# A change to a kernel

A Trainium2 kernel in raw Bass. Each change is traced through the code before it is run; then its result is given, and at the end why.

## The inputs

From the reference program:

~~~python
D_MODEL = 1024
BATCH = 1
SEQ = 256
DEPTH = 2
DEC_BATCH = 8
DEC_SEQ = 1
PAST_LEN = 2048
PAGE_SIZE = 128
SSM_HEAD_DIM = 64
SSM_INNER = D_MODEL
SSM_HEADS = SSM_INNER // SSM_HEAD_DIM
SSM_GROUPS = 2
SSM_STATE = 128
CONV_WIDTH = 4
CONV_DIM = SSM_INNER + 2 * SSM_GROUPS * SSM_STATE
SSD_CHUNK = 128
CMLP_WIDTH = D_MODEL
CMLP_GROUPS = 8
CMLP_GROUP_DIM = CMLP_WIDTH // CMLP_GROUPS
CMLP_CHUNK = 128
FFN_DIM = 2816
N_EXPERTS = 8
TOP_K = 2
EPS = 1e-6
IN_SIZES = (SSM_INNER, CONV_DIM, SSM_HEADS, CMLP_WIDTH, CMLP_WIDTH, D_MODEL, D_MODEL)
IN_DIM = SSM_INNER + CONV_DIM + SSM_HEADS + 2 * CMLP_WIDTH + 2 * D_MODEL
kernel_name = 'hybrid_ssd_chunkmlp_moe_step'
~~~

The reference program's inputs, by name, type and shape:

~~~text
x_prompt: float32 [1, 256, 1024]
x_sample: float32 [8, 1, 1024]
state_ssm: float32 [2, 8, 16, 64, 128]
state_conv: float32 [2, 8, 3, 1536]
c_prompt: float32 [1, 1024]
c_sample: float32 [8, 1024]
w_mod: float32 [2, 1024, 6144]
b_mod: float32 [2, 6144]
mix_pre_g: float32 [2, 1024]
mix_post_g: float32 [2, 1024]
ffn_pre_g: float32 [2, 1024]
ffn_post_g: float32 [2, 1024]
w_in: float32 [2, 1024, 6672]
conv_w: float32 [2, 4, 1536]
conv_b: float32 [2, 1536]
dt_bias: float32 [2, 16]
a_log: float32 [2, 16]
d_skip: float32 [2, 16]
ssm_norm_g: float32 [2, 1024]
w_ssd_out: float32 [2, 1024, 1024]
cmlp_ln_g: float32 [2, 1024]
cmlp_ln_b: float32 [2, 1024]
w_spatial: float32 [2, 8, 128, 128]
b_spatial: float32 [2, 8, 128]
w_cmlp_out: float32 [2, 1024, 1024]
w_o: float32 [2, 1024, 1024]
ffn_wg: float32 [1, 1024, 2816]
ffn_wu: float32 [1, 1024, 2816]
ffn_wd: float32 [1, 2816, 1024]
router_w: float32 [1, 1024, 8]
router_b: float32 [1, 8]
exp_wg: float32 [1, 8, 1024, 2816]
exp_wu: float32 [1, 8, 1024, 2816]
exp_wd: float32 [1, 8, 2816, 1024]
~~~

## The kernel

This version passes the check below. Parts that the changes do not touch are left out, as marked.

~~~python
from contextlib import ExitStack
import concourse.bass as bass
from concourse import mybir
F32 = mybir.dt.float32
F32R = mybir.dt.float32r
ALU = mybir.AluOpType
ACT = mybir.ActivationFunctionType
AX = mybir.AxisListType
P = 128
# ... lines 10 to 17 stand in the diff
tok_turned tok_ready x_tok b_tok xdt_ready bt_ready cb_ready cbm_ready cumb_ready seg_ready ce_exp
last_ready wend_arg wend_ready mix_exp mix_ready ce_ready xw_ready y_part y_taken st_part st_ready
st_turned st_copied st_out
bc_turned bc_ready bc_spread s_in0 s_in1 s_new s_out0 s_out1 samp_used samp_done
# ... lines 22 to 27 left out
def hybrid_ssd_chunkmlp_moe_step(nc, A, O):
    D = A["x_prompt"].shape[2]
    S = A["x_prompt"].shape[1]
    B = A["x_sample"].shape[0]
    L = A["w_in"].shape[0]
    T = S + B
    KT = D // P
    H = A["a_log"].shape[1]
    HD = D // H
    NS = A["state_ssm"].shape[-1]
    CD = A["conv_w"].shape[2]
    CT = CD // P
    CK = A["conv_w"].shape[1]
    G = (CD - D) // (2 * NS)
    R = H // G
    F = A["ffn_wg"].shape[2]
    FT = F // P
    E = A["exp_wg"].shape[1]
    Q = 128
# ... lines 47 to 52 stand in the diff
    for name in ("u", "v", "ga", "gb"):
        IN_COL[name] = at
        at += D
    IN_CHUNKS = {"xbc": CD // CW, "z": D // CW, "u": D // CW, "v": D // CW, "ga": D // CW, "gb": D // CW}
    KG = [(k, min(KT, FT - k)) for k in range(0, FT, KT)]
    N0, Q0 = {}, {}
    n = q = 0
    def phase(key, chunks, groups):
        nonlocal n, q
# ... lines 62 to 69 stand in the diff
            phase((name, l), k, k)
        for name in ("ssd_out", "cmlp_out", "w_o"):
            phase((name, l), KT // MT, KT // MT)
        for e in range(1 if l % 2 == 0 else E):
            phase(("gu", l, e), 2 * FT // MT, 2 * FT // MT)
            phase(("wd", l, e), len(KG) * KT // MT, KT // MT)
    EN = 2 * FT // MT + len(KG) * KT // MT
    EQ = 2 * FT // MT + KT // MT
    ROWS = {}
    at = 0
    for name, rows in (("b_mod", 6 * KT), ("mix_pre_g", KT), ("mix_post_g", KT), ("ffn_pre_g", KT),
                       ("ffn_post_g", KT), ("conv_w", CK * CT), ("conv_b", CT), ("ssm_norm_g", KT),
                       ("cmlp_ln_g", KT), ("cmlp_ln_b", KT)):
        ROWS[name] = (at, rows)
        at += rows
    NROW = at
    RT = -(-NROW // P)
    assert ROWS["conv_b"][0] == P
    ctx = ExitStack()
# ... lines 89 to 97 stand in the diff
        xlo = sb("xlo", [P, KT, T], F32R)
        rs = sb("rs", [P, 2, T])
        ident = sb("ident", [P, P])
        ones = sb("ones", [P, P])
        tri = sb("tri", [P, P])
        earlier = sb("earlier", [P, E, E])
# ... lines 104 to 111 stand in the diff
        rw = sb("rw", [P, KT, E])
        rb = sb("rb", [1, E])
        spb = sb("spb", [KT, L, Q])
        w00 = sb("w00", [KT, L])
# ... lines 116 to 120 left out
        sgb = sb("sgb", [P, KT, T], F32, mixer)
# ... lines 122 to 141 left out
        ysm = sb("ysm", [P, KT, B], F32, mixer)
        tmp = sb("tmp", [P, CT, B], F32, mixer)
        diag = sb("diag", [KT, 2, KT], F32, mixer)
# ... lines 145 to 150 stand in the diff
        sg = sb("sg", [P, MT, T], F32, ffn)
        gu = sb("gu", [P, MT, T], F32, ffn)
        cbc = sb("cbc", [P, E, T], F32, ffn)
        lg = sb("lg", [P, 3, E], F32, ffn)
        cmp_ = sb("cmp_", [P, E, E], F32, ffn)
        eqm = sb("eqm", [P, E, E], F32, ffn)
        rank = sb("rank", [P, 3, E], F32, ffn)
        top = sb("top", [P, 3, 8], F32, ffn)
# ... lines 159 to 165 stand in the diff
        tail = ce[:, :, :].rearrange("p h q -> p (h q)")
        sring = ce[:, :, :].rearrange("p (s k) n -> p s k n", s=2)
        sprod = xw[:, :].rearrange("p (k n) -> p k n", k=KT)
        hst = mix[:, 0:KT, :]
        vtok = mix[:, :, :].rearrange("p (c g) q -> p c (g q)", c=NQ)
        wsp = ce[:, 0:KT, :]
        wT = xdt[:, :].rearrange("p (g q) -> p g q", g=KT)
        acc = ctx.enter_context(nc.psum_tensor("acc", [P, 4, 512], F32))
# ... lines 174 to 180 stand in the diff
        block = ctx.enter_context(nc.Block())
        def row(name, l, k=None):
            r0, rows = ROWS[name]
# ... lines 184 to 228 stand in the diff
            ins.then_inc(sem["w_used"], 1)
        def pe_phase(pe, key, count, hi, lo, cols, peel=0):
            n0, q0 = N0[key], Q0[key]
            def body(i):
                for c in range(2):
                    if not (isinstance(i, int) and q0 + c + 2 * i < 2):
                        pe.wait_ge(acc_free[(q0 + c) % 2], (q0 + c) // 2 + i)
                    products(pe, n0 + c + 2 * i, (n0 + c) % 2, (q0 + c) % 2, True, True, hi, lo, cols)
            loop(pe, count // 2, body, peel)
        def act_phase(act, key, count, epilogue=None, peel=0):
            n0, q0 = N0[key], Q0[key]
            def body(i):
                for c in range(2):
                    split_hi(act, n0 + c + 1, i)
                    if epilogue:
                        act.wait_ge(sem["w_used"], n0 + c + 1 + 2 * i)
                        pair = (q0 + c) % 2
                        epilogue(i, c, acc[:, 2 * pair:2 * pair + 2, 0:T]).then_inc(acc_free[pair], 1)
            loop(act, count // 2, body, peel)
        def dve_phase(dve, key, count, epilogue=None, peel=0, cols=T):
            n0, q0 = N0[key], Q0[key]
            def body(i):
                for c in range(2):
                    split_lo(dve, n0 + c + 1, i)
                    if epilogue:
                        dve.wait_ge(sem["w_used"], n0 + c + 1 + 2 * i)
                        pair = (q0 + c) % 2
                        epilogue(i, c, acc[:, 2 * pair:2 * pair + 2, 0:cols]).then_inc(acc_free[pair], 1)
            loop(dve, count // 2, body, peel)
        def xs(part):
            return lambda k: part[:, k, :]
# ... lines 260 to 266 stand in the diff
                load(sp, n, n % 2, H, A["w_in"][l].rearrange("(k p) m -> p k m", p=P)[:, :, D + CD:D + CD + H])
                for name in ("z", "u", "v", "ga", "gb"):
                    load_phase(sp, (name, l), A["w_in"][l], IN_COL[name], IN_CHUNKS[name])
                for name, w in (("ssd_out", A["w_ssd_out"]), ("cmlp_out", A["w_cmlp_out"]), ("w_o", A["w_o"])):
                    load_phase(sp, (name, l), w[l], 0, KT // MT)
                def expert(e, wg, wu, wd):
                    n0 = N0["gu", l, 0]
                    gv, uv = (w.rearrange("(k p) m -> p k m", p=P) for w in (wg, wu))
                    dv = wd.rearrange("(k p) m -> p k m", p=P)
                    def gates(i):
                        a = sp.snap(CW * i)
# ... lines 278 to 281 left out
                    n1 = N0["wd", l, 0]
# ... lines 283 to 291 left out
                if l % 2 == 0:
                    expert(0, A["ffn_wg"][l // 2], A["ffn_wu"][l // 2], A["ffn_wd"][l // 2])
                else:
                    with sp.Fori(0, E) as e:
                        expert(e, A["exp_wg"][l // 2, e], A["exp_wu"][l // 2, e], A["exp_wd"][l // 2, e])
        @block.gpsimd
        def _(pool):
            pool.wait_ge(sem["ctok_zero"], 1)
            pool.dma_start(ctok[0:1, :], A["c_prompt"]).then_inc(sem["c_in"], 16)
            pool.dma_start(ctok[1:1 + B, :], A["c_sample"]).then_inc(sem["c_in"], 16)
            pool.memset(ident[:, :], 0.0).then_inc(sem["ident_zero"], 1)
# ... lines 303 to 309 stand in the diff
                               pattern=[[1, P]], channel_multiplier=-1).then_inc(sem["consts"], 1)
            pool.affine_select(out=spread[:, :], in_=spread[:, :], compare_op=ALU.is_ge, fill=0.0, base=0,
                               pattern=[[1, D]], channel_multiplier=-HD).then_inc(sem["consts"], 1)
            pool.wait_ge(sem["consts"], 3)
            pool.affine_select(out=spread[:, :], in_=spread[:, :], compare_op=ALU.is_ge, fill=0.0, base=HD - 1,
# ... lines 315 to 320 stand in the diff
                           else A["vectors"][name][l].rearrange("(c p) -> c p", p=P))
                    c0 = (l * RT + r0 // P) * P
                    pool.dma_start(ptok[r0 % P:r0 % P + rows, c0:c0 + P], src).then_inc(sem["params_in"], 16)
            for l in range(L):
                pool.dma_start(stok[0:B * (CK - 1), l * CD:(l + 1) * CD],
                               A["state_conv"][l].rearrange("b k c -> (b k) c")).then_inc(sem["states_in"], 16)
            for c in range(NQ):
                pool.dma_start(xtok[:, c * D:(c + 1) * D], A["x_prompt"][0, c * Q:(c + 1) * Q, :]).then_inc(sem["x_in"], 16)
            pool.dma_start(xtok[0:B, NQ * D:(NQ + 1) * D], A["x_sample"][:, 0, :]).then_inc(sem["x_in"], 16)
            for k, v in enumerate((A["dt_bias"], A["a_log"], A["d_skip"])):
                pool.dma_start(headp[:, k, :], v.rearrange("l h -> h l"), allow_slow_non_contiguous=True).then_inc(sem["sp_in"], 16)
            pool.dma_start(spb[:, :, :], A["b_spatial"].rearrange("l g q -> g l q")).then_inc(sem["sp_in"], 16)
            for l in range(L):
                pool.dma_start(w00[:, l:l + 1], A["w_spatial"][l, :, 0, 0:1], allow_slow_non_contiguous=True).then_inc(sem["sp_in"], 16)
            pool.dma_start(rw[:, :, :], A["router_w"][0].rearrange("(k p) e -> p k e", p=P)).then_inc(sem["route_in"], 16)
            pool.dma_start(rb[:, :], A["router_b"]).then_inc(sem["route_in"], 16)
            pool.dma_start(O["conv_s"][:, :, 0:CK - 2, :], A["state_conv"][:, :, 1:CK - 1, :]).then_inc(sem["conv_keep"], 16)
            for l in range(L):
# ... lines 339 to 345 left out
                pool.wait_ge(sem["y_part"], (l + 1) * NQ)
# ... lines 347 to 360 left out
                pool.dma_start(wsp, A["w_spatial"][l].rearrange("g t s -> t g s")).then_inc(sem["w_sp_in"], 16)
# ... lines 362 to 366 left out
            pool.dma_start(O["y_s"][:, 0, :], xtok[0:B, NQ * D:(NQ + 1) * D]).then_inc(sem["y_out"], 16)
            pool.wait_ge(sem["y_out"], 16 * (NQ + 1))
            pool.wait_ge(sem["conv_keep"], 16)
            pool.wait_ge(sem["tail_out"], 32 * L)
            pool.wait_ge(sem["st_out"], 16 * L)
            for s in range(2):
                pool.wait_ge(s_out[s], 8 * L * B)
            pool.wait_ge(sem["vs_out"], 16 * L)
        @block.tensor
        def _(pe):
            def sum_tiles(v, src, out, k0=0, k1=KT):
                for k in range(k0, k1):
                    ins = pe.matmul(out, ones[:, :], src[:, k, :], start=k == k0, stop=k == k1 - 1)
                return ins
# ... lines 381 to 387 stand in the diff
            ins.then_inc(sem["c_turned"], 1)
            pe.wait_ge(sem["params_in"], 16 * L * len(ROWS))
            for l in range(L):
                for r in range(RT):
                    rows = min(P, NROW - r * P)
                    c0 = (l * RT + r) * P
                    ins = pe.transpose(ms[:, 1, l * NROW + r * P:l * NROW + r * P + rows], ptok[0:rows, c0:c0 + P],
                                       ident[0:rows, 0:rows])
            ins.then_inc(sem["params_turned"], 1)
            SR = B * (CK - 1)
            pe.wait_ge(sem["states_in"], 16 * L)
# ... lines 399 to 402 left out
            ins.then_inc(sem["state_turned"], 1)
            pe.wait_ge(sem["x_in"], 16 * (NQ + 1))
            pe.wait_ge(sem["state_ready"], 1)
            pe.wait_ge(sem["params_ready"], 1)
            pe.wait_ge(sem["c_lo"], 1)
            for c in range(NQ + 1):
                rows = Q if c < NQ else B
                if c >= 2:
                    pe.wait_ge(sem["x_ready"], c - 1)
                for k in range(KT):
                    bank = 2 * (c % 2) + k // 4
# ... lines 414 to 426 stand in the diff
                for name in ("z", "u", "v", "ga", "gb"):
                    pe_phase(pe, (name, l), IN_CHUNKS[name], xs(xhi), xs(xlo), T)
                for k in range(CT):
                    ins = pe.transpose(ms[0:CK - 1 + B, k // 4, (k % 4) * P:(k % 4 + 1) * P],
                                       xrawv[:, k, S:S + CK - 1 + B], ident[:, :])
# ... lines 432 to 480 left out
                pe.wait_ge(sem["st_ready"], (l + 1) * NQ)
                pe.wait_ge(sem["y_taken"], (l + 1) * NQ)
# ... lines 483 to 514 left out
                for c in range(NQ):
                    if c:
                        pe.wait_ge(sem["v_tok_ready"], l * NQ + c)
# ... lines 518 to 522 left out
                pe.wait_ge(sem["v_tok_ready"], (l + 1) * NQ)
# ... lines 524 to 562 left out
                def expert(e):
                    n0, q0 = N0["gu", l, 0], Q0["gu", l, 0]
                    def gates(i):
                        for c in range(2):
                            pe.wait_ge(acc_free[(q0 + c) % 2], (q0 + c) // 2 + i + EQ // 2 * e)
# ... lines 568 to 571 left out
                    n1, q1 = N0["wd", l, 0], Q0["wd", l, 0]
                    def downs(i):
                        for g in range(2):
                            pair = (q1 + g) % 2
                            pe.wait_ge(acc_free[pair], (q1 + g) // 2 + i + EQ // 2 * e)
                            for s, (k0, nk) in enumerate(KG):
                                pe.wait_ge(acc_free[(q0 + 1) % 2], (q0 + 1) // 2 + (k0 + nk) // MT + EQ // 2 * e)
# ... lines 579 to 590 left out
            pe.wait_ge(sem["x_ready"], 3 + 2 * L)
# ... lines 592 to 600 left out
        def _(act):
            def norm_sq(v, src):
                act.activation(hf[:, :, :], src[:, :, :], ACT.Square).then_inc(sem["sq_ready"], 1)
            def norm_rs(v):
                act.wait_ge(sem["inv_ready"], v)
                act.activation(rs[:, 0, :], rs[:, 0, :], ACT.Sqrt).then_inc(sem["rs_ready"], 1)
            def hi_of_x(v, src):
                act.activation(xhi[:, :, :], src[:, :, :], ACT.Copy).then_inc(sem["xs_hi"], 1)
# ... lines 609 to 624 stand in the diff
                hi_of_x(5 * l + 1, hf)
                S3 = CK - 1
                act_phase(act, ("xbc", l), IN_CHUNKS["xbc"], lambda i, c, banks: act.activation(
                    xrawv[:, bass.ds(4 * i + 2 * c, 2), S3:S3 + T], banks, ACT.Copy))
                split_hi(act, N0["dt", l] + 1, 0)
# ... lines 630 to 635 stand in the diff
                act.activation(tail[0:CK - 1 + B, 0:CD], msf[0:CK - 1 + B, 0:CD], ACT.Copy).then_inc(sem["tail_ready"], 1)
                act.wait_ge(sem["conv_done"], l + 1)
                act.activation(xc[:, :], xc[:, :], ACT.Silu).then_inc(sem["xc_ready"], 1)
                act.wait_ge(sem["dt_abs"], l + 1)
# ... lines 640 to 643 left out
                act.activation(spx[:, :, :], ms[:, 3, 0:KT * (2 * B + 1)].rearrange("p (k c) -> p k c", k=KT),
                               ACT.Copy).then_inc(sem["spread_copied"], 1)
                for c in range(NQ):
# ... lines 647 to 660 left out
                    if c == 0:
                        act.wait_ge(sem["st_part"], v + 1)
                        act.activation(hT[:, :], msf[:, 1024:2048], ACT.Copy).then_inc(sem["st_ready"], 1)
                act.wait_ge(sem["st_turned"], l + 1)
                act.activation(hst.rearrange("p k n -> p (k n)"), msf[:, 0:1024], ACT.Copy).then_inc(sem["st_copied"], 1)
                act.wait_ge(sem["bc_turned"], l + 1)
                act.activation(bct[:, :], ms[0:B, 2, :], ACT.Copy).then_inc(sem["bc_ready"], 1)
# ... lines 668 to 679 left out
                act.activation(xw[0:B, :], msf[0:B, 0:D], ACT.Copy).then_inc(sem["vs_copied"], 1)
                act.wait_ge(sem["st_out"], 16 * (l + 1))
                for c in range(NQ):
                    act.wait_ge(sem["v_tok"], l * NQ + c + 1)
                    act.activation(vtok[:, c, :], msf[:, 0:D], ACT.Copy).then_inc(sem["v_tok_ready"], 1)
# ... lines 685 to 688 left out
                act.wait_ge(sem["w_used"], N0["cmlp_out", l])
# ... lines 690 to 695 left out
                act.wait_ge(acc_free[0], Q0["gu", l, 0] // 2 + Q0["gu", l, 0] % 2)
                act.wait_ge(acc_free[1], Q0["gu", l, 0] // 2)
                norm_sq(4 * l + 2, zs)
                norm_rs(4 * l + 2)
                act.wait_ge(sem["x_ready"], 4 + 2 * l)
# ... lines 701 to 705 left out
                if l % 2:
# ... lines 707 to 710 left out
                    act.activation(comb[:, :], ms[0:E, 2, 0:T], ACT.Copy).then_inc(sem["combine_ready"], 1)
                    for e in range(E):
                        act.wait_ge(sem["combine_spread"], e + 1)
                        act.activation(cbc[:, e, :], ms[:, e % 4, 0:T], ACT.Copy).then_inc(sem["combine_spread_ready"], 1)
# ... lines 715 to 746 stand in the diff
                    with act.Fori(0, E - 1) as e:
                        expert(e, 1 + FT // MT, False)
                    expert(E - 1, 1 + FT // MT, True)
                act.wait_ge(acc_free[0], Q0["wd", l, 0] // 2 + (KT // MT // 2) + (EQ // 2 * (E - 1) if l % 2 else 0)
                            + (Q0["wd", l, 0] % 2))
                act.wait_ge(acc_free[1], Q0["wd", l, 0] // 2 + (KT // MT // 2) + (EQ // 2 * (E - 1) if l % 2 else 0))
                norm_sq(4 * l + 4, facc)
                norm_rs(4 * l + 4)
                if l < L - 1:
                    act.wait_ge(sem["x_ready"], 5 + 2 * l)
        @block.vector
        def _(dve):
# ... lines 759 to 774 left out
            def modulated(l, k, v, hv):
# ... lines 776 to 782 left out
                dve.tensor_tensor(hf[:, :, S:T], hf[:, :, S:T], sh[:, :, 1:1 + B], ALU.add).then_inc(sem["h_ready"], 1)
            def add_normed(l, k, v, src):
                norm_inv(v)
                dve.wait_ge(sem["rs_ready"], v)
                then(dve.tensor_tensor(src[:, :, :], src[:, :, :], bc(rs[:, 0, :], 1, [P, KT, T]), ALU.mult))
                g = mod[:, l, (3 * k + 2) * KT:(3 * k + 3) * KT, :]
                for t in range(KT):
                    dve.scalar_tensor_tensor(out=x[:, t, 0:S], in0=src[:, t, 0:S], scalar=g[:, t, 0:1],
                                             in1=x[:, t, 0:S], op0=ALU.mult, op1=ALU.add)
# ... lines 792 to 806 stand in the diff
            for c in range(NQ + 1):
                rows = Q if c < NQ else B
                dve.wait_ge(sem["x_turned"], c + 1)
                b0 = 2 * (c % 2)
# ... lines 811 to 824 stand in the diff
                    g = mod[:, l, (3 * k + 2) * KT:(3 * k + 3) * KT, :]
                    dve.scalar_tensor_tensor(out=sc, in0=sc, scalar=1.0, in1=bc(row(pre, l), 2, [P, KT, NC]),
                                             op0=ALU.add, op1=ALU.mult)
# ... lines 828 to 833 stand in the diff
                ins = dve.memset(xrawv[:, :, 0:CK - 1], 0.0)
                then(ins)
                dve_phase(dve, ("xbc", l), IN_CHUNKS["xbc"])
                n, q = N0["dt", l], Q0["dt", l]
                split_lo(dve, n + 1, 0)
                dve.wait_ge(sem["w_used"], n + 1)
                dve.tensor_scalar(dth[:, 1, :], acc[0:H, 2 * (q % 2), 0:T], headp[:, 0, l:l + 1], None, ALU.add) \
                    .then_inc(acc_free[q % 2], 1)
                for name in ("z", "u", "v", "ga", "gb"):
                    dve_phase(dve, (name, l), IN_CHUNKS[name])
                for k in range(CK):
                    for t in range(CT):
                        src = xrawv[:, t, k:k + S]
# ... lines 847 to 861 left out
                dve.tensor_tensor(xs_, xs_, bc(row("conv_b", l), 2, [P, CT, B]), ALU.add).then_inc(sem["conv_done"], 1)
# ... lines 863 to 883 left out
                for c in range(NQ):
# ... lines 885 to 890 left out
                    dve.tensor_tensor(xdt[:, :].rearrange("p (h d) -> p h d", h=H),
                                      msf[:, 0:D].rearrange("p (h d) -> p h d", h=H),
                                      bc(tokp[:, 1, :], 2, [P, H, HD]), ALU.mult).then_inc(sem["xdt_ready"], 1)
                    dve.wait_ge(sem["cb_ready"], v + 1)
                    dve.tensor_tensor(cbm[:, :, :], ms[:, 3, 0:G * Q].rearrange("p (g q) -> p g q", g=G),
                                      bc(tri[:, :], 1, [P, G, Q]), ALU.mult).then_inc(sem["cbm_ready"], 1)
                    dve.wait_ge(sem["cumb_ready"], v + 1)
                    last = ms[:, :, :].rearrange("p b (h q) -> p (b h) q", q=Q)[:, :, Q - 1]
                    then(dve.tensor_copy(lastc[:, :], last))
                    dve.tensor_tensor(wend[:, :], lastc[:, :], tokp[:, 0, :], ALU.subtract).then_inc(sem["wend_arg"], 1)
# ... lines 901 to 906 left out
                    dve.tensor_tensor(xw[:, :].rearrange("p (h d) -> p h d", h=H),
                                      xdt[:, :].rearrange("p (h d) -> p h d", h=H),
                                      bc(wend[:, :], 2, [P, H, HD]), ALU.mult).then_inc(sem["xw_ready"], 1)
# ... lines 910 to 928 left out
                    if c:
# ... lines 930 to 933 left out
                        dve.tensor_tensor(hT[:, :], hT[:, :], msf[:, 1024:2048], ALU.add).then_inc(sem["st_ready"], 1)
                then(dve.tensor_tensor(dtx[:, :, :], xcv[:, 0:KT, S:T], spx[:, :, B:2 * B], ALU.mult))
                for b in range(B):
# ... lines 937 to 950 left out
                    dve.tensor_tensor(Sb, Sb, sprod, ALU.add).then_inc(sem["s_new"], 1)
                    dve.wait_ge(sem["s_new"], l * B + b + 1)
                    then(dve.tensor_tensor(Pv, Sv, bcast(G), ALU.mult))
                    dve.tensor_reduce(ysm[:, :, b], sprod, AX.X, ALU.add).then_inc(sem["samp_used"], 1)
# ... lines 955 to 984 left out
                dve.wait_ge(sem["sp_in"], 16 * (4 + L))
# ... lines 986 to 989 left out
                dve.tensor_tensor(wT, msf[:, 1024:2048].rearrange("p (g q) -> p g q", g=KT),
                                  bc(tri[:, :], 1, [P, KT, Q]), ALU.mult).then_inc(sem["w_ready"], 1)
# ... lines 992 to 997 left out
                for c in range(NQ):
                    dve.wait_ge(sem["sp_out"], l * NQ + c + 1)
# ... lines 1000 to 1005 left out
                for p in range(2):
                    dve.wait_ge(acc_free[p], (Q0["w_o", l] + 1 - p) // 2)
                dve.tensor_tensor(hf[:, :, :], sga[:, :, :], sgb[:, :, :], ALU.add).then_inc(sem["merged"], 1)
# ... lines 1009 to 1011 left out
                dve.wait_ge(sem["x_ready"], 4 + 2 * l)
# ... lines 1013 to 1015 left out
                if l % 2:
# ... lines 1017 to 1033 left out
                    then(dve.tensor_reduce(rsum[:, :], rank[:, :, :], AX.X, ALU.add))
                    then(dve.reciprocal(rsum[:, :], rsum[:, :]))
                    dve.tensor_tensor(rank[:, :, :], rank[:, :, :], bc(rsum[:, :], 2, [P, 3, E]), ALU.mult) \
# ... lines 1037 to 1039 left out
                    dve.memset(facc[:, :, :], 0.0).then_inc(sem["gu_ready"], 1)
                    dve.wait_ge(sem["gu_ready"], 1)
                else:
                    then(dve.memset(facc[:, :, :], 0.0))
# ... lines 1044 to 1058 stand in the diff
                        if gated:
                            dve.tensor_tensor(sg[:, :, :], sg[:, :, :], cbc[:, bass.ds(e, 1), :].to_broadcast([P, MT, T]),
                                              ALU.mult).then_inc(sem["sg_ready"], 1)
                            dve.wait_ge(sem["sg_ready"], 1 + i + FT // MT * e)
                        dve.tensor_tensor(gu[:, :, :], sg[:, :, :], up, ALU.mult).then_inc(sem["gu_ready"], 1)
                        dve.wait_ge(sem["g_hi"], gb + 1 + i + FT // MT * e)
                        dve.tensor_tensor(glo[:, bass.ds(2 * i, 2), :], gu[:, :, :],
                                          ghi[:, bass.ds(2 * i, 2), :].bitcast(F32), ALU.subtract) \
                            .then_inc(acc_free[pair], 1)
                    with dve.Fori(0, FT // MT) as i:
                        gates(i)
                    n1, q1 = N0["wd", l, 0], Q0["wd", l, 0]
                    C = 2 * len(KG)
                    def downs(i, last=False):
                        for g in range(2):
# ... lines 1074 to 1080 stand in the diff
                            dve.tensor_tensor(f, f, acc[:, 2 * pair:2 * pair + 2, 0:T], ALU.add) \
                                .then_inc(acc_free[pair], 1)
                    if last:
                        downs(0)
                        downs(1, True)
                    else:
                        with dve.Fori(0, KT // MT // 2) as i:
# ... lines 1088 to 1095 left out
                dve.wait_ge(sem["x_ready"], 5 + 2 * l)
# ... lines 1097 to 1129 left out
~~~

## The check

Each version is built for the chip and then run in the instruction-level simulator with its race detector on. The run must end, and the outputs must be finite and agree with the reference within bounds. A version can fail by a data race, a semaphore race, a deadlock, NaN or inf, wrong values, a read of memory that it has not written, or a refusal by the build. The simulator fills memory that was never written with NaN and refuses most reads of bytes that still belong to an earlier tile. The race detector takes semaphore waits and drains, with what follows from them, as order. Queue order serves between TensorE's matmuls and transposes, except in the row-tile case below; on another engine it does not order a compute instruction's write after an earlier compute instruction's read, whatever the distance. It also counts as data races, when nothing orders them, two engines on one PSUM bank and 32-partition quadrant, reads included; two matmuls from different row tiles of one tiling mode into one bank and quadrant; and two Pool instructions in which different Q7 cores both read or both write the same 16 partitions, the cores being counted from each operand's start partition. A wait on an engine's compute instruction covers its earlier compute instructions. Most reads of SBUF or PSUM bytes last written under another tensor's name are refused, padding included.

## Change 1, to the kernel above

~~~diff
--- before.py
+++ after.py
@@ -10,8 +10,8 @@
 MT = 2
 CW = MT * P
 SEMAPHORES = """params_in ctok_zero c_in x_in states_in ident_zero consts ones_ready
-c_silu c_turned c_hi c_lo params_turned params_ready state_turned state_ready x_turned x_ready
-raw_full0 raw_full1 hi_ready lo_ready w_used acc_free0 acc_free1
+c_silu c_turned cst_zero c_hi c_lo mt_ready folded mod_added params_turned params_ready state_turned state_ready x_turned x_ready
+raw_full0 raw_full1 raw_full2 hi_ready lo_ready w_used acc_free0 acc_free1
 sq_ready ssq_ready inv_ready rs_ready h_ready xs_hi xs_lo mod_ready a_exp
 conv_done xc_ready tail_turned tail_ready tail_out
 dt_biased dt_abs dt_exp dt_ready a_scaled cum_ready samp_decay spread_ready spread_copied
@@ -47,6 +47,8 @@
     NQ = S // Q
     EPS = 1e-6
     NC = B + 2
+    CL = 32
+    R3 = 3
     assert D == 1024 and T % 2 == 0 and NS == P and 2 * HD == P and F % CW == 0 and NQ == 2 and B == E == 8
     IN_COL = {"xbc": D, "z": 0}
     at = D + CD + H
@@ -62,8 +64,8 @@
         N0[key], Q0[key] = n, q
         n += chunks
         q += groups
-    for l in range(L):
-        phase(("mod", l), 6 * KT // MT, 6 * KT // MT)
+    phase("mod", L * 6 * KT // MT, 0)
+    M3 = n // R3
     for l in range(L):
         for name in ("xbc", "dt", "z", "u", "v", "ga", "gb"):
             k = IN_CHUNKS.get(name, 1)
@@ -89,9 +91,9 @@
     with ctx:
         def sb(name, shape, dt=F32, where=ctx):
             return where.enter_context(nc.sbuf_tensor(name, shape, dt))
-        raw = sb("raw", [P, 2, KT, CW])
-        whi = sb("whi", [P, 2, KT, CW], F32R)
-        wlo = sb("wlo", [P, 2, KT, CW], F32R)
+        raw01 = sb("raw01", [P, 2, KT, CW])
+        whi01 = sb("whi01", [P, 2, KT, CW], F32R)
+        wlo01 = sb("wlo01", [P, 2, KT, CW], F32R)
         x = sb("x", [P, KT, T])
         hf = sb("hf", [P, KT, T])
         xhi = sb("xhi", [P, KT, T], F32R)
@@ -104,8 +106,7 @@
         spread = sb("spread", [H, D])
         PT = sb("PT", [P, L, NROW])
         mod = sb("mod", [P, L, 6 * KT, NC])
-        chi = sb("chi", [P, KT, NC], F32R)
-        clo = sb("clo", [P, KT, NC], F32R)
+        fold = sb("fold", [CL + NC, NC])
         stT = sb("stT", [P, L, CT, B * (CK - 1)])
         headp = sb("headp", [H, 3, L])
         expa = sb("expa", [H, L])
@@ -145,6 +146,10 @@
         spc = sb("spc", [P, 2, KT], F32, mixer)
         mixer.close()
         ffn = ExitStack()
+        raw2 = sb("raw2", [P, KT, CW], F32, ffn)
+        whi2 = sb("whi2", [P, KT, CW], F32R, ffn)
+        wlo2 = sb("wlo2", [P, KT, CW], F32R, ffn)
+        cst = sb("cst", [P, KT, P], F32R, ffn)
         ghi = sb("ghi", [P, FT, T], F32R, ffn)
         glo = sb("glo", [P, FT, T], F32R, ffn)
         facc = sb("facc", [P, KT, T], F32, ffn)
@@ -159,7 +164,13 @@
         rsum = sb("rsum", [P, 3], F32, ffn)
         comb = sb("comb", [E, T], F32, ffn)
         ffn.close()
+        raw = [raw01[:, 0], raw01[:, 1], raw2[:, :, :]]
+        whi = [whi01[:, 0], whi01[:, 1], whi2[:, :, :]]
+        wlo = [wlo01[:, 0], wlo01[:, 1], wlo2[:, :, :]]
         ctok = xdt
+        mtok = sgb[:, :, :].rearrange("p k t -> p (k t)")[:, 0:R3 * CW].rearrange("p (s c) -> p s c", s=R3)
+        bmod = sgb[:, :, :].rearrange("p k t -> p (k t)")[:, R3 * CW:R3 * CW + L * 6 * KT]
+        modf = mod[:, :, :, :].rearrange("p l r c -> p (l r) c")
         ptok = mix[:, :, :].rearrange("p h q -> p (h q)")
         stok = xc
         xtok = xraw
@@ -174,7 +185,7 @@
         ms = ctx.enter_context(nc.psum_tensor("ms", [P, 4, 512], F32))
         msf = ms[:, :, :].rearrange("p b n -> p (b n)")
         sem = {s: ctx.enter_context(nc.semaphore(s)) for s in SEMAPHORES}
-        raw_full = [sem["raw_full0"], sem["raw_full1"]]
+        raw_full = [sem["raw_full0"], sem["raw_full1"], sem["raw_full2"]]
         acc_free = [sem["acc_free0"], sem["acc_free1"]]
         s_in = [sem["s_in0"], sem["s_in1"]]
         s_out = [sem["s_out0"], sem["s_out1"]]
@@ -184,45 +195,44 @@
             return PT[:, l, r0:r0 + rows] if k is None else PT[:, l, r0 + k:r0 + k + 1]
         def bc(ap, axis, shape):
             return ap.unsqueeze(axis).to_broadcast(shape)
+        def later(i, n):
+            return not isinstance(i, int) or i >= n
         def loop(eng, count, body, peel=0):
             for i in range(peel):
                 body(i)
             if count > peel:
-                with eng.Fori(peel, count) as i:
-                    body(i)
+                with eng.Fori(0, count - peel) as i:
+                    body(i + peel)
         def load(sp, n, slot, dst_cols, src, nk=KT):
             sp.wait_ge(sem["lo_ready"], n - 1)
-            sp.dma_start(raw[:, slot, 0:nk, 0:dst_cols], src).then_inc(raw_full[slot], 16)
-        def load_phase(sp, key, w, col0, count, peel=0):
+            sp.dma_start(raw[slot][:, 0:nk, 0:dst_cols], src).then_inc(raw_full[slot], 16)
+        def landed(base):
+            return 16 * (M3 + (base - N0["xbc", 0]) // 2 + 1)
+        def load_phase(sp, key, w, col0, count):
             n0 = N0[key]
             wv = w.rearrange("(k p) m -> p k m", p=P)
             def body(i):
                 for c in range(2):
-                    a = col0 + CW * c + 2 * CW * i
-                    a = a if isinstance(i, int) else sp.snap(a)
-                    if isinstance(i, int) and n0 + c + 2 * i < 2:
-                        sp.dma_start(raw[:, c, :, :], wv[:, :, a:a + CW]).then_inc(raw_full[c], 16)
-                    else:
-                        load(sp, n0 + c + 2 * i, (n0 + c) % 2, CW, wv[:, :, bass.ds(a, CW)])
-            loop(sp, count // 2, body, peel)
-        def split_hi(act, base, i, step=2):
+                    a = sp.snap(col0 + CW * c + 2 * CW * i)
+                    load(sp, n0 + c + 2 * i, (n0 + c) % 2, CW, wv[:, :, bass.ds(a, CW)])
+            loop(sp, count // 2, body)
+        def split_hi(act, base, i, step=2, e=0):
             slot = base % 2
-            act.wait_ge(raw_full[slot], 16 * (base // 2 + 1) + 16 * (step // 2) * i)
-            if not (isinstance(i, int) and base + step * i < 2):
-                act.wait_ge(sem["w_used"], base - 1 + step * i)
-            act.activation(whi[:, slot, :, :], raw[:, slot, :, :], ACT.Copy).then_inc(sem["hi_ready"], 1)
-        def split_lo(dve, base, i, step=2):
+            act.wait_ge(raw_full[slot], landed(base) + 8 * step * i + 8 * EN * e)
+            act.wait_ge(sem["w_used"], base - 1 + step * i + EN * e)
+            act.activation(whi[slot], raw[slot], ACT.Copy).then_inc(sem["hi_ready"], 1)
+        def split_lo(dve, base, i, step=2, e=0):
             slot = base % 2
-            dve.wait_ge(sem["hi_ready"], base + 1 + step * i)
-            dve.tensor_tensor(wlo[:, slot, :, :], raw[:, slot, :, :], whi[:, slot, :, :].bitcast(F32),
-                              ALU.subtract).then_inc(sem["lo_ready"], 1)
+            dve.wait_ge(sem["hi_ready"], base + 1 + step * i + EN * e)
+            dve.tensor_tensor(wlo[slot], raw[slot], whi[slot].bitcast(F32), ALU.subtract) \
+                .then_inc(sem["lo_ready"], 1)
         def products(pe, n, slot, pair, first, last, hi, lo, cols, nk=KT, tiles=MT):
             pe.wait_ge(sem["lo_ready"], n + 1)
             for j in range(tiles):
                 out = acc[:, 2 * pair + j, 0:cols]
                 for k in range(nk):
-                    a = whi[:, slot, k, j * P:(j + 1) * P]
-                    b = wlo[:, slot, k, j * P:(j + 1) * P]
+                    a = whi[slot][:, k, j * P:(j + 1) * P]
+                    b = wlo[slot][:, k, j * P:(j + 1) * P]
                     pe.matmul(out, a, hi(k), start=first and k == 0, stop=False)
                     pe.matmul(out, a, lo(k), start=False, stop=False)
                     ins = pe.matmul(out, b, hi(k), start=False, stop=last and k == nk - 1)
@@ -260,7 +270,16 @@
         @block.sync
         def _(sp):
             for l in range(L):
-                load_phase(sp, ("mod", l), A["w_mod"][l], 0, 6 * KT // MT, peel=1 if l == 0 else 0)
+                wv = A["w_mod"][l].rearrange("(k p) m -> p k m", p=P)
+                per = 6 * KT // MT // R3
+                def body(i):
+                    for c in range(R3):
+                        a = sp.snap(R3 * CW * i + CW * c)
+                        if not (isinstance(i, int) and l == 0):
+                            sp.wait_ge(sem["lo_ready"], l * per * R3 + c - 2 + R3 * i)
+                        sp.dma_start(raw[c], wv[:, :, bass.ds(a, CW)]).then_inc(raw_full[c], 16)
+                loop(sp, per, body, 1 if l == 0 else 0)
+            sp.wait_ge(sem["lo_ready"], N0["xbc", 0])
             for l in range(L):
                 load_phase(sp, ("xbc", l), A["w_in"][l], IN_COL["xbc"], IN_CHUNKS["xbc"])
                 n = N0["dt", l]
@@ -303,7 +322,8 @@
             pool.memset(tri[:, :], 1.0).then_inc(sem["ident_zero"], 1)
             pool.memset(spread[:, :], 1.0).then_inc(sem["ident_zero"], 1)
             pool.memset(earlier[:, :, :], 1.0).then_inc(sem["ident_zero"], 1)
-            pool.wait_ge(sem["ident_zero"], 4)
+            pool.memset(fold[:, :], 0.0).then_inc(sem["ident_zero"], 1)
+            pool.wait_ge(sem["ident_zero"], 5)
             pool.affine_select(out=ident[:, :], in_=ident[:, :], compare_op=ALU.not_equal, fill=1.0, base=0,
                                pattern=[[-1, P]], channel_multiplier=1).then_inc(sem["consts"], 1)
             pool.affine_select(out=tri[:, :], in_=tri[:, :], compare_op=ALU.is_ge, fill=0.0, base=0,
@@ -315,6 +335,9 @@
                                pattern=[[-1, D]], channel_multiplier=HD).then_inc(sem["consts"], 1)
             pool.affine_select(out=earlier[:, :, :], in_=earlier[:, :, :], compare_op=ALU.is_gt, fill=0.0, base=0,
                                pattern=[[1, E], [-1, E]], channel_multiplier=0).then_inc(sem["consts"], 1)
+            pool.wait_ge(sem["consts"], 5)
+            pool.tensor_copy(fold[0:NC, :], ident[0:NC, 0:NC]).then_inc(sem["consts"], 1)
+            pool.tensor_copy(fold[CL:CL + NC, :], ident[CL:CL + NC, CL:CL + NC]).then_inc(sem["consts"], 1)
             for l in range(L):
                 for name, (r0, rows) in ROWS.items():
                     src = (A["conv_w"][l].rearrange("k (c p) -> (k c) p", p=P) if name == "conv_w"
@@ -381,7 +404,7 @@
             def norm(v):
                 pe.wait_ge(sem["sq_ready"], v)
                 sum_tiles(v, hf, ms[:, 0, 0:T]).then_inc(sem["ssq_ready"], 1)
-            pe.wait_ge(sem["consts"], 5)
+            pe.wait_ge(sem["consts"], 7)
             pe.wait_ge(sem["c_silu"], 1)
             for k in range(KT):
                 ins = pe.transpose(ms[:, 0, NC * k:NC * (k + 1)], ctok[0:NC, k * P:(k + 1) * P], ident[0:NC, 0:NC])
@@ -414,13 +437,32 @@
                     ins = pe.transpose(ms[:, bank, (k % 4) * P:(k % 4) * P + rows],
                                        xtok[0:rows, c * D + k * P:c * D + (k + 1) * P], ident[0:rows, 0:rows])
                 ins.then_inc(sem["x_turned"], 1)
-            for l in range(L):
-                pe_phase(pe, ("mod", l), 6 * KT // MT, lambda k: chi[:, k, :], lambda k: clo[:, k, :], NC,
-                         peel=1 if l == 0 else 0)
+            def fold_chunk(m, c):
+                pe.wait_ge(sem["mt_ready"], m + 1)
+                if not isinstance(m, int) or m >= R3:
+                    pe.wait_ge(sem["mod_added"], m - 2)
+                for j in range(MT):
+                    ins = pe.matmul(ms[:, c, j * NC:(j + 1) * NC], mtok[0:CL + NC, c, j * P:(j + 1) * P], fold[:, :],
+                                    start=True, stop=True)
+                ins.then_inc(sem["folded"], 1)
+            def mod_body(i):
+                for c in range(R3):
+                    pe.wait_ge(sem["lo_ready"], c + 1 + R3 * i)
+                    if later(i, 1):
+                        pe.wait_ge(sem["mt_ready"], c - 2 + R3 * i)
+                    for k in range(KT):
+                        pe.matmul(acc[:, c, 0:CW], cst[:, k, :], whi[c][:, k, :], start=k == 0, stop=False)
+                        ins = pe.matmul(acc[:, c, 0:CW], cst[:, k, :], wlo[c][:, k, :], start=False, stop=k == KT - 1)
+                    ins.then_inc(sem["w_used"], 1)
+                    if later(i, 1) or c >= 2:
+                        fold_chunk(R3 * i + c - 2, (c - 2) % R3)
+            loop(pe, N0["xbc", 0] // R3, mod_body, 2)
+            for m in (N0["xbc", 0] - 2, N0["xbc", 0] - 1):
+                fold_chunk(m, m % R3)
             for l in range(L):
                 norm(4 * l + 1)
                 pe.wait_ge(sem["xs_lo"], 5 * l + 1)
-                pe_phase(pe, ("xbc", l), IN_CHUNKS["xbc"], xs(xhi), xs(xlo), T)
+                pe_phase(pe, ("xbc", l), IN_CHUNKS["xbc"], xs(xhi), xs(xlo), T, peel=1 if l == 0 else 0)
                 n, q = N0["dt", l], Q0["dt", l]
                 pe.wait_ge(acc_free[q % 2], q // 2)
                 products(pe, n, n % 2, q % 2, True, True, xs(xhi), xs(xlo), T, tiles=1)
@@ -609,16 +651,39 @@
             act.wait_ge(sem["c_in"], 32)
             act.activation(ctok[0:NC, :], ctok[0:NC, :], ACT.Silu).then_inc(sem["c_silu"], 1)
             act.wait_ge(sem["c_turned"], 1)
-            act.activation(chi[:, :, :], ms[:, 0, 0:KT * NC].rearrange("p (k c) -> p k c", k=KT), ACT.Copy) \
+            act.wait_ge(sem["cst_zero"], 1)
+            act.activation(cst[:, :, 0:NC], ms[:, 0, 0:KT * NC].rearrange("p (k c) -> p k c", k=KT), ACT.Copy) \
                 .then_inc(sem["c_hi"], 1)
-            split_hi(act, 0, 0)
-            act_phase(act, ("mod", 0), 6 * KT // MT, peel=1)
-            act_phase(act, ("mod", 1), 6 * KT // MT)
+            def mod_rows(m, c):
+                act.wait_ge(sem["w_used"], m + 1)
+                if not isinstance(m, int) or m >= R3:
+                    act.wait_ge(sem["folded"], m - 2)
+                act.activation(mtok[0:CL + NC, c, :], acc[0:CL + NC, c, 0:CW], ACT.Copy).then_inc(sem["mt_ready"], 1)
+            NM = N0["xbc", 0]
+            def mod_body(i, last=False):
+                for c in range(R3):
+                    if not (last and c == R3 - 1):
+                        s = (c + 1) % R3
+                        act.wait_ge(raw_full[s], 16 * ((c + 1) // R3 + 1) + 16 * i)
+                        if later(i, 1) or c >= 2:
+                            act.wait_ge(sem["w_used"], c - 1 + R3 * i)
+                        act.activation(whi[s], raw[s], ACT.Copy).then_inc(sem["hi_ready"], 1)
+                    if later(i, 1) or c >= 1:
+                        mod_rows(R3 * i + c - 1, (c - 1) % R3)
+            act.wait_ge(raw_full[0], 16)
+            act.activation(whi[0], raw[0], ACT.Copy).then_inc(sem["hi_ready"], 1)
+            mod_body(0)
+            mod_body(1)
+            with act.Fori(0, NM // R3 - 3) as i:
+                mod_body(i + 2)
+            mod_body(NM // R3 - 1, True)
+            mod_rows(NM - 1, (NM - 1) % R3)
             act.wait_ge(sem["sp_in"], 16 * (4 + L))
             act.activation(expa[:, :], headp[:, 1, :], ACT.Exp).then_inc(sem["a_exp"], 1)
             for l in range(L):
                 if l == 0:
                     act.wait_ge(sem["x_ready"], 3)
+                    split_hi(act, N0["xbc", 0], 0)
                 norm_sq(4 * l + 1, x)
                 norm_rs(4 * l + 1)
                 act.wait_ge(sem["h_ready"], 2 * l + 1)
@@ -630,6 +695,7 @@
                 for name, dst, fn in (("z", zs, ACT.Silu), ("u", ub, ACT.Gelu_apprx_tanh),
                                       ("v", vb, ACT.Gelu_apprx_tanh), ("ga", sga, ACT.Sigmoid),
                                       ("gb", sgb, ACT.Sigmoid)):
+                    act.preload_act_table(fn)
                     act_phase(act, (name, l), IN_CHUNKS[name], lambda i, c, banks, dst=dst, fn=fn: act.activation(
                         dst[:, bass.ds(4 * i + 2 * c, 2), :], banks, fn))
                 act.wait_ge(sem["tail_turned"], l + 1)
@@ -715,32 +781,28 @@
                 def expert(e, pairs_before, last):
                     n0, q0 = N0["gu", l, 0], Q0["gu", l, 0]
                     def gates(i):
-                        split_hi_at(n0 + 1, i, e)
+                        split_hi(act, n0 + 1, i, 2, e)
                         act.wait_ge(sem["w_used"], n0 + 1 + 2 * i + EN * e)
                         act.wait_ge(sem["gu_ready"], pairs_before + i + FT // MT * e)
                         act.activation(sg[:, :, :], acc[:, 2 * (q0 % 2):2 * (q0 % 2) + 2, 0:T], ACT.Silu) \
                             .then_inc(acc_free[q0 % 2], 1)
-                        split_hi_at(n0 + 2, i, e)
+                        split_hi(act, n0 + 2, i, 2, e)
                         act.wait_ge(sem["gu_ready"], pairs_before + 1 + i + FT // MT * e)
                         act.activation(ghi[:, bass.ds(2 * i, 2), :], gu[:, :, :], ACT.Copy).then_inc(sem["g_hi"], 1)
-                    def split_hi_at(base, i, e, per=2):
-                        slot = base % 2
-                        act.wait_ge(raw_full[slot], 16 * (base // 2 + 1) + 8 * per * i + 8 * EN * e)
-                        act.wait_ge(sem["w_used"], base - 1 + per * i + EN * e)
-                        act.activation(whi[:, slot, :, :], raw[:, slot, :, :], ACT.Copy).then_inc(sem["hi_ready"], 1)
                     with act.Fori(0, FT // MT) as i:
                         gates(i)
                     n1 = N0["wd", l, 0]
                     C = 2 * len(KG)
                     def downs(i, last=False):
                         for c in range(C - (1 if last else 0)):
-                            split_hi_at(n1 + c + 1, i, e, C)
+                            split_hi(act, n1 + c + 1, i, C, e)
                     if last:
                         downs(0)
                         downs(1, True)
                     else:
                         with act.Fori(0, KT // MT // 2) as i:
                             downs(i)
+                act.preload_act_table(ACT.Silu)
                 if l % 2 == 0:
                     expert(0, 1, False)
                 else:
@@ -792,15 +854,17 @@
                 then(dve.tensor_tensor(src[:, :, S:T], src[:, :, S:T], g[:, :, 1:1 + B], ALU.mult))
                 dve.tensor_tensor(x[:, :, S:T], x[:, :, S:T], src[:, :, S:T], ALU.add).then_inc(sem["x_ready"], 1)
             dve.memset(ctok[0:NC, :], 0.0).then_inc(sem["ctok_zero"], 1)
+            dve.memset(cst[:, :, :].bitcast(F32), 0.0).then_inc(sem["cst_zero"], 1)
             then(dve.memset(ones[:, :], 1.0))
             dve.wait_ge(sem["c_hi"], 1)
-            dve.tensor_tensor(clo[:, :, :], ms[:, 0, 0:KT * NC].rearrange("p (k c) -> p k c", k=KT),
-                              chi[:, :, :].bitcast(F32), ALU.subtract).then_inc(sem["c_lo"], 1)
-            split_lo(dve, 0, 0)
+            dve.tensor_tensor(cst[:, :, CL:CL + NC], ms[:, 0, 0:KT * NC].rearrange("p (k c) -> p k c", k=KT),
+                              cst[:, :, 0:NC].bitcast(F32), ALU.subtract).then_inc(sem["c_lo"], 1)
             dve.wait_ge(sem["params_turned"], 1)
             dve.tensor_copy(PT[:, :, :].rearrange("p l r -> p (l r)"), ms[:, 1, 0:L * NROW]) \
                 .then_inc(sem["params_ready"], 1)
             dve.wait_ge(sem["params_ready"], 1)
+            b0 = ROWS["b_mod"][0]
+            dve.tensor_copy(bmod.rearrange("p (l r) -> p l r", l=L), PT[:, :, b0:b0 + 6 * KT])
             dve.wait_ge(sem["state_turned"], 1)
             dve.tensor_copy(stT[:, :, :, :].rearrange("p l c r -> p l (c r)"), ms[:, 2:4, 0:CT * B * (CK - 1)]) \
                 .then_inc(sem["state_ready"], 1)
@@ -811,14 +875,29 @@
                 dve.tensor_copy(x[:, :, c * Q:c * Q + rows].rearrange("p (b k) t -> p b k t", b=2),
                                 ms[:, b0:b0 + 2, :].rearrange("p b (k t) -> p b k t", t=P)[:, :, :, 0:rows]) \
                     .then_inc(sem["x_ready"], 1)
-            for l in range(L):
-                b0 = ROWS["b_mod"][0]
-                dve_phase(dve, ("mod", l), 6 * KT // MT, lambda i, c, banks, l=l: dve.tensor_tensor(
-                    mod[:, l, bass.ds(4 * i + 2 * c, 2), :], banks,
-                    bc(PT[:, l, bass.ds(4 * i + 2 * c + b0, 2)], 2, [P, MT, NC]), ALU.add),
-                    peel=1 if l == 0 else 0, cols=NC)
-            dve.wait_ge(acc_free[0], 6 * KT // MT * L // 2)
-            dve.wait_ge(acc_free[1], 6 * KT // MT * L // 2)
+            NM = N0["xbc", 0]
+            def mod_lo(m, s):
+                dve.wait_ge(sem["hi_ready"], m + 1)
+                dve.tensor_tensor(wlo[s], raw[s], whi[s].bitcast(F32), ALU.subtract).then_inc(sem["lo_ready"], 1)
+            def mod_add(m, s):
+                dve.wait_ge(sem["folded"], m + 1)
+                c0 = MT * m if isinstance(m, int) else dve.snap(MT * m)
+                dve.tensor_tensor(modf[:, bass.ds(c0, MT), :], ms[:, s, 0:MT * NC].rearrange("p (j c) -> p j c", j=MT),
+                                  bc(bmod[:, bass.ds(c0, MT)], 2, [P, MT, NC]), ALU.add).then_inc(sem["mod_added"], 1)
+            def mod_body(i, last=False):
+                for c in range(R3):
+                    if not (last and c == R3 - 1):
+                        mod_lo(R3 * i + c + 1, (c + 1) % R3)
+                    if later(i, 1):
+                        mod_add(R3 * i + c - R3, c)
+            mod_lo(0, 0)
+            mod_body(0)
+            with dve.Fori(0, NM // R3 - 2) as i:
+                mod_body(i + 1)
+            mod_body(NM // R3 - 1, True)
+            for m in range(NM - R3, NM):
+                mod_add(m, m % R3)
+            dve.wait_ge(sem["mod_added"], NM)
             for l in range(L):
                 for k, (pre, post) in enumerate((("mix_pre_g", "mix_post_g"), ("ffn_pre_g", "ffn_post_g"))):
                     sc = mod[:, l, (3 * k + 1) * KT:(3 * k + 2) * KT, :]
@@ -828,6 +907,7 @@
                     ins = dve.tensor_tensor(g, g, bc(row(post, l), 2, [P, KT, NC]), ALU.mult)
             ins.then_inc(sem["mod_ready"], 1)
             dve.wait_ge(sem["mod_ready"], 1)
+            split_lo(dve, N0["xbc", 0], 0)
             for l in range(L):
                 modulated(l, 0, 4 * l + 1, 2 * l + 1)
                 lo_of_x(5 * l + 1, hf)
@@ -1044,15 +1124,10 @@
                 def expert(e, gated, last):
                     n0, q0 = N0["gu", l, 0], Q0["gu", l, 0]
                     gb = 0 if l % 2 == 0 else FT // MT
-                    def split_at(base, i, per=2):
-                        slot = base % 2
-                        dve.wait_ge(sem["hi_ready"], base + 1 + per * i + EN * e)
-                        dve.tensor_tensor(wlo[:, slot, :, :], raw[:, slot, :, :], whi[:, slot, :, :].bitcast(F32),
-                                          ALU.subtract).then_inc(sem["lo_ready"], 1)
                     def gates(i):
-                        split_at(n0 + 1, i)
+                        split_lo(dve, n0 + 1, i, 2, e)
                         pair = (q0 + 1) % 2
-                        split_at(n0 + 2, i)
+                        split_lo(dve, n0 + 2, i, 2, e)
                         dve.wait_ge(sem["w_used"], n0 + 2 + 2 * i + EN * e)
                         dve.wait_ge(acc_free[q0 % 2], q0 // 2 + 1 + i + EQ // 2 * e)
                         up = acc[:, 2 * pair:2 * pair + 2, 0:T]
@@ -1074,7 +1149,7 @@
                             for s in range(len(KG)):
                                 c = g * len(KG) + s
                                 if not (last and c == C - 1):
-                                    split_at(n1 + c + 1, i, C)
+                                    split_lo(dve, n1 + c + 1, i, C, e)
                             dve.wait_ge(sem["w_used"], n1 + g * len(KG) + len(KG) + C * i + EN * e)
                             pair = (q1 + g) % 2
                             f = facc[:, bass.ds(4 * i + 2 * g, 2), :]
~~~

### Trace

1. Hunks in order.
- Semaphores: `cst_zero`, `mt_ready`, `folded`, `mod_added` and `raw_full2` are added.
- `CL=32`, `R3=3`. One phase "mod" of 48 chunks has 0 groups, so `M3=16`, `N0["xbc",0]=48` and `Q0["xbc",0]=0`.
- Rings: raw/whi/wlo become lists of three, the third in the ffn stack with `cst`. `fold` replaces chi/clo. `mtok` and `bmod` lie in sgb.
- Helpers: `loop` runs from 0 with `i + peel`; `landed` and merged `split_hi`/`split_lo`.
- SP: three-slot mod loads.
- Pool: memset and two copies for `fold`.
- PE: mod products into acc banks 0..2, folds into ms banks 0..2; `xbc` is peeled for layer 0.
- ACT: `cst`, `mod_rows`, a mod loop, an early `split_hi` of chunk 48, table preloads.
- DVE: `cst` zeroing, `bmod`, `mod_lo`, `mod_add`, an early `split_lo`; expert splits renamed.

2. SP loads. Chunk n waits `l * per * R3 + c - 2 + R3 * i` = n-2, with per = 8. Chunk 3 waits lo_ready>=1, chunk 24 waits 22, chunk 47 waits 45. The slot's former chunk n-3 is therefore split first, so each `raw_full[c]` has only one load in flight. The peeled trip calls `sp.snap` on a plain int; whether the builder takes that is not shown.

3. Hand-over to two slots. Each of slots 0 and 1 received 16 mod loads, so its count is 256. `landed(48)` = 16*(16+0+1) = 272 and `landed(49)` = 272 on slot 1, both right. Chunk 48 goes to raw slot 0 after `sp.wait_ge(sem["lo_ready"], N0["xbc", 0])`. `split_hi` waits w_used>=47, while slot 0's last user was chunk 45 (w_used 46). In the experts EN = 22+12 = 34, so 8*EN*e is 17 loads per slot per expert, as before.

4. `fold` on Pool. Its memset precedes `wait_ge(sem["ident_zero"], 5)`, and the copies follow `wait_ge(sem["consts"], 5)`, which covers all five selects. Do different Q7 cores collide? The copy to partitions 32..41 counts as core 0 by its start, while the memset used core 2 there. The ident_zero wait orders those writes, and the consts wait orders the reads of ident. Both copies use core 0. PE waits consts>=7. Closed.

5. `cst`. DVE zeroes it, ACT waits `cst_zero` and writes columns 0..9, and DVE waits `c_hi` and writes 32..41. PE waits `c_lo`. All 128 columns are written, so acc rows 10..31 are zeros and `mtok[0:42]` is finite. Row m plus row 32+m through `fold` gives hi plus lo. Values are right.

6. Space and aliases. The ffn stack grows by 3*8192+4096 = 28672 bytes over mixer tensors. sgb's offset depends on lines 116 to 120, which are left out, as does the new ffn extent against lines 122 to 141. Nothing printed shows a clash.

7. PE and ACT mod loops. Chunk n=3i+c writes acc bank c after mt_ready>=n-2, so `mod_rows(n-3)` has read it. PE then folds m=n-2 into ms bank m%3 after mt_ready>=m+1 and, for m>=3, mod_added>=m-2. First trip: chunks 0, 1, 2, then fold 0. Trip 1: folds 1, 2, 3; fold 3 waits mod_added>=1. Trip 15: folds 43, 44, 45; afterwards 46 and 47. ACT writes whi for n=c+1+3i after w_used>=n-2, and `mod_rows(m)` waits folded>=m-2. Trip 15 gives chunks 46 and 47 and rows 44, 45, 46, then row 47. The counts agree.

8. Deadlock? DVE issues lo(n) after add(n-5). Fold n-5 follows PE chunk n-3, which needs lo(n-3) and, through mt_ready, earlier rows. ACT's rows(n-2) need fold(n-5), likewise earlier. The cycle does not close, so there is no hang.

9. First fold into ms bank 0 against the x copies: `fold_chunk(0)` needs mt_ready, which stems from PE's chunk 0, which waited lo_ready>=1. DVE increments that after its x copies, so they are covered. The `bmod` copy carries no increment but lies before `mod_lo(0, 0)`, so the folded wait reaches it by the same chain.

10. DVE tail. Trip 15 runs lo 46, add 42, lo 47, add 43, add 44. Then `for m in range(NM - R3, NM)` runs adds 45, 46, 47 on ms banks 0, 1, 2. `mod_add(45)` reads `ms[:, 0, 0:20]` and raises mod_added to 46.

11. Who uses ms bank 0 next? After fold 47 PE runs `norm(1)`: `pe.wait_ge(sem["sq_ready"], v)` and `sum_tiles(v, hf, ms[:, 0, 0:T])`, a start=True write of columns 0..263 on all partitions. Is it ordered after add 45? PE's last mod_added wait is in fold 47: m-2 = 45, which covers adds 0..44 only.

12. Does sq_ready bring the order? ACT reaches `norm_sq(1, x)` after `mod_rows(47)` (w_used>=48, folded>=45), sp_in, x_ready>=3 and `split_hi(act, 48, 0)`. That last waits raw_full0>=272 and w_used>=47. The load behind 272 waited lo_ready>=48, which is `mod_lo(47)`, before adds 43, 44 and 45 on DVE. The x_ready value of 3 dates from the prologue. No link reaches add 45. The final `dve.wait_ge(sem["mod_added"], NM)` holds DVE alone.

13. Bank 0 thus has a VectorE read and a TensorE write with nothing between them, where the columns also overlap. The PSUM page of the Trainium skill says that the hardware does not arbitrate such a pair and that a bank must be guarded by semaphores. The old version kept mod results in acc and made no such ms reads. The chunk 48 load probably makes ACT late enough in time, but elapsed time is not an order to the detector.

14. Remaining: acc banks 0..3 at the peeled xbc trip are safe, because fold 47 waited mt_ready>=48. xbc's second trip waits acc_free>=1, right. Expert splits keep their w_used and hi_ready values.

15. Ranking: the missing order between `mod_add(45)` and `norm(1)` on ms bank 0 holds on every schedule. The snap of an int and the unseen layout are only open points. Forecast: a data race on PSUM, reported at layer 0's first norm.

Verdict before the run: it fails with a data race (chance of passing: 10 in 100).

### Result

The version failed with a data race.

~~~text
PsumBankConflict: PSUM bank conflict (core 0): PE WRITE(ms) and the earlier DVE READ(ms) both use PSUM bank 4, partitions 0-31, and nothing orders them: the earlier instruction is DVE instruction #104 and engine PE is only synchronized with DVE instructions through #103.
Prior Instruction I-6584 : DVE TensorTensor wait:S[folded]>=46 out=[dt.float32@mod_set+900:[[960, 128], [1, 20]]] in=[dt.float32@ms_set:[[2048, 128], [1, 20]], dt.float32@sgb_set+858:[[2112, 128], [1, 2], [0, 10]]] op=AluOpType.add  update:S[mod_added]++1
Current Instruction I-1267 :  PE Matmult wait:S[sq_ready]>=1 out=[dt.float32@ms_set:[[2048, 128], [1, 264]]] in=[dt.float32@hf_set:[[2112, 128], [1, 264]], dt.float32@ones_set:[[128, 128], [1, 128]]] start_tensor_calc=True stop_tensor_calc=False tile_size=(128, 128) tile_position=(0, 0) 
~~~

## Trying a fix

Steps 10 to 13 already found this fault. DVE instruction #104, waiting folded>=46, is `mod_add(45)` on ms bank 0; PE's Matmult waiting sq_ready>=1 is `norm(1)`. PE knows DVE only through #103. It needs a wait for all 48 adds after the last folds.

~~~diff
--- before.py
+++ after.py
@@ -460,4 +460,5 @@
             for m in (N0["xbc", 0] - 2, N0["xbc", 0] - 1):
                 fold_chunk(m, m % R3)
+            pe.wait_ge(sem["mod_added"], N0["xbc", 0])
             for l in range(L):
                 norm(4 * l + 1)
~~~

The count 48 includes adds 45, 46 and 47, so ms banks 0, 1 and 2 are all released before the first norm. Those adds need only folds that PE has already issued, so the wait cannot close a cycle. It adds no storage and no increment. The remaining risk is a fault hidden behind this one, above all an overlap of the enlarged ffn stack with mixer tensors on left-out lines. A pass is likely. Chance of passing: 80 in 100.

The patched version passed the check.

The run confirms that the conflict on `ms` is gone and that the feared layout overlap does not show; the patched version was not run on a chip. The patch cures the fault. It gives up overlap between the last adds and PE's first norm. A count of 46 would cover bank 0 there, and `xs_lo` comes later on DVE than adds 46 and 47; that smaller count was not run.

## Why change 1 failed

The rule is the check's and the PSUM page's: two engines on one bank and quadrant need an order. In the earlier kernel, mod results sat in `acc`, so norm met no such read. On a chip the hazard is real if the accesses meet; the chunk 48 load before the norm makes that unlikely in time.

The trace in hindsight. Steps 10 to 12 decided it, and they hold. Step 2's doubt about `sp.snap` on an int is settled, since the build went through. Step 6 rested on left-out lines; the patched version keeps that layout, so the check has no objection to it. Step 13's remark that ACT is probably late is a guess about time. No second fault was named, and step 9's closing agrees with the x copies not being reported: the patched version adds no wait for them and passes.

To carry over. When a software-pipelined ring of PSUM banks is drained after its loop, compare the producer's last back-pressure wait with the reader's last trips, and check that the next user of each bank is ordered, by its own wait or by what follows from other waits, after every read of that bank.
